# A change to a kernel

A Trainium2 kernel in raw Bass. Each change is traced through the code before it is run; then its result is given, and at the end why.

## The inputs

From the reference program:

~~~python
D_MODEL = 2048
BATCH = 1
SEQ = 256
DEPTH = 2
CHUNK = 64
EPS = 1e-6
D_MIX = D_MODEL
D_LRU = D_MIX // 2
LRU_BLOCKS = 16
LRU_BLOCK = D_LRU // LRU_BLOCKS
CONV_WIDTH = 4
LRU_C = 8.0
HEAD_DIM = 64
N_Q_HEADS = (D_MIX - D_LRU) // HEAD_DIM
N_KV_HEADS = 2
Q_PER_KV = N_Q_HEADS // N_KV_HEADS
Q_DIM = N_Q_HEADS * HEAD_DIM
KV_DIM = N_KV_HEADS * HEAD_DIM
IN_COLS = 2 * D_LRU + Q_DIM + 2 * KV_DIM
WINDOW = 128
WINDOW_CHUNKS = WINDOW // CHUNK
S5_GROUP = 16
S5_GROUPS = D_MODEL // S5_GROUP
S5_STATE = 64
D_FF = 4 * D_MODEL
N_EVEN = (DEPTH + 1) // 2
N_ODD = DEPTH // 2
NEG_INF = -1e30
kernel_name = "hybrid_rglru_swa_sink_s5_trunk"
~~~

The reference program's inputs, by name, type and shape:

~~~text
x: float32 [1, 256, 2048]
mix_norm_e: float32 [1, 2048]
w_in_e: float32 [1, 2048, 3328]
conv_w: float32 [1, 4, 1024]
conv_b: float32 [1, 1024]
lru_wa: float32 [1, 16, 64, 64]
lru_ba: float32 [1, 1024]
lru_wx: float32 [1, 16, 64, 64]
lru_bx: float32 [1, 1024]
lru_lambda: float32 [1, 1024]
q_gain: float32 [1, 64]
k_gain: float32 [1, 64]
sinks: float32 [1, 16]
w_out_e: float32 [1, 2048, 2048]
mix_norm_o: float32 [1, 2048]
s5_lam_re: float32 [1, 128, 64]
s5_lam_im: float32 [1, 128, 64]
s5_log_step: float32 [1, 128]
s5_b_re: float32 [1, 128, 64, 16]
s5_b_im: float32 [1, 128, 64, 16]
s5_c_re: float32 [1, 128, 16, 64]
s5_c_im: float32 [1, 128, 16, 64]
s5_d: float32 [1, 2048]
w_glu: float32 [1, 2048, 4096]
ffn_norm: float32 [2, 2048]
w_up: float32 [2, 2048, 8192]
w_down: float32 [2, 8192, 2048]
~~~

## The kernel

This version passes the check below. Parts that the changes do not touch are left out, as marked.

~~~python
from contextlib import ExitStack, contextmanager
import math
import concourse.bass as bass
from concourse import mybir
F32 = mybir.dt.float32
F32R = mybir.dt.float32r
ACT = mybir.ActivationFunctionType
ALU = mybir.AluOpType
AX = mybir.AxisListType
P = 128
D = 2048
L = 256
# ... lines 13 to 23 left out
FF = 4 * D
QTR = FF // D
UK = 4
NU = KC // UK
TW = 2 * P
NT = 64
TPC = 4
SH = 16
CT = 4
NC4 = L // CT
NSLOT = 6
S_IN, S_OUT, S_DIR, S_COS, S_SIN, S_ALL = 0, 512, 1024, 1280, 1536, 2048
# ... lines 36 to 42 left out
V_ALONE = 13
# ... lines 44 to 50 left out
P_GLU = P_MLP0 + 16 * QTR
# ... lines 52 to 61 left out
    def __init__(self, sem, value=0):
        self.sem, self.start, self.count, self.seen = sem, value, 0, 0
# ... lines 64 to 78 left out
def trips(eng, n, *per_trip):
    entry = [t.value for t, _ in per_trip]
    seen = [t.seen for t, _ in per_trip]
    with eng.Fori(0, n) as i:
        for (t, k), at in zip(per_trip, entry):
            t.start, t.count = at + i * k, 0
        yield i
        for (t, k), was in zip(per_trip, seen):
            assert t.seen - was == k, (t.sem, t.seen - was, k)
    for (t, k), at, was in zip(per_trip, entry, seen):
        t.start, t.count, t.seen = at + n * k, 0, was + n * k
def trunk_kernel(nc, x, mix_norm_e, w_in_e, conv_w, conv_b, lru_wa, lru_ba, lru_wx, lru_bx, lru_lambda,
# ... lines 91 to 94 left out
    with ctx:
        def sb(name, shape, dt=F32, on=ctx):
            return on.enter_context(nc.sbuf_tensor(name, shape, dt))
        def sem(name):
            return ctx.enter_context(nc.semaphore(name))
# ... lines 100 to 102 left out
        xT = sb("xT", [P, KC, L])
# ... lines 104 to 118 left out
        with ExitStack() as o:
            xin = sb("xin", [P, 2, D], on=o)
# ... lines 121 to 171 left out
        ident = sb("ident", [P, P])
# ... lines 173 to 186 left out
        ps = ctx.enter_context(nc.psum_tensor("ps", [P, 4, 512], F32))
        px = ctx.enter_context(nc.psum_tensor("px", [P, 4, 512], F32))
# ... lines 189 to 215 left out
        pair_read = sem("pair_read")
        hid_ready = sem("hid_ready")
        op_hi = sem("op_hi")
        a1_ready = sem("a1_ready")
# ... lines 220 to 224 left out
        rms_var = sem("rms_var")
# ... lines 226 to 260 left out
        expd = sem("expd")
        probs = sem("probs")
        p_t = sem("p_t")
        p_copied = sem("p_copied")
        att_o = sem("att_o")
        d_zero = sem("d_zero")
        d_loaded = sem("d_loaded")
        ct_mm = sem("ct_mm")
        ct_ready = sem("ct_ready")
        bp_ready = sem("bp_ready")
        cti_ident = sem("cti_ident")
        win_ready = sem("win_ready")
        kd1_ready = sem("kd1_ready")
        k_mm = sem("k_mm")
        kx_ready = sem("kx_ready")
        wout_ready = sem("wout_ready")
        uc_ready = sem("uc_ready")
        pp_zero = sem("pp_zero")
        last_squares = sem("last_squares")
        half_done = sem("half_done")
        half_crossed = sem("half_crossed")
# ... lines 282 to 288 stand in the diff
        s5_rot = sem("s5_rot")
        s5_z = sem("s5_z")
        s5_rho = sem("s5_rho")
        s5_g = sem("s5_g")
        s5_p = sem("s5_p")
        s5_sum = sem("s5_sum")
        s5_y = sem("s5_y")
        s5_ge = sem("s5_ge")
        s5_hi = sem("s5_hi")
        zeroed = sem("zeroed")
        block = ctx.enter_context(nc.Block())
        braw = bc[:, 0].rearrange("p k (j h) -> p k j h", h=SH)
        craw = bc[:, 1].rearrange("p k (c n) -> p k c n", c=KC)
        kshift = bc.rearrange("p w k (c n) -> p (w k) c n", c=KC)
        kdir = stg.rearrange("p b (c n) -> p (b c) n", n=TPC * HD)
        identg = ident.rearrange("p (t g h) -> p g t h", t=TPC, g=2)
        W = [s5w[:, k, :] for k in range(20)]
        step, a, hb, tmp, s2, c2, ac, ea, th = W[:9]
        lre, lim = lcol[:, 0, :], lcol[:, 1, :]
        em1, mask, t1, t2_, sinb, cosb, X, Y = W[9:17]
        cr, ci, n2 = coef[:, 0, :], coef[:, 1, :], W[19]
        S = [ls[:, k, :] for k in range(6)]
        def steps_of(c):
            return slice(TPC * c, TPC * c + TPC)
        def win_bank():
            return px[:, 0:2, 0:4 * (HD + SH)].rearrange("p b (t n) -> p b t n", t=2)
        def ct_bank():
            return px[:, 2, 0:2 * HD].rearrange("p (k n) -> p k n", k=2)
        def ct_of(c, k):
            return cti[:, c % 2, :, k * (HD + SH):k * (HD + SH) + SH]
        def v_bank(c):
            bank = ps[:, 1] if c % 2 and c < V_ALONE else px[:, 0]
            return bank.rearrange("p (t k n) -> p t k n", t=TPC, k=2)
        def y_bank():
            return px[:, 2, 0:L].rearrange("p (t n) -> p t n", t=TPC)
        def rho_bank():
            return px[:, 1, :].rearrange("p (t k n) -> p t k n", t=TPC, k=2)
        def g_bank():
            return px[:, 3, :].rearrange("p (t k n) -> p t k n", t=TPC, k=2)
# ... lines 328 to 334 left out
            return slot_of(c)[:, S_COS:S_SIN].rearrange("p (t n) -> p t n", t=TPC).unsqueeze(2)\
                .to_broadcast([P, TPC, 2, NC4])
        def sin_of(c):
            return slot_of(c)[:, S_SIN:S_ALL].rearrange("p (t k n) -> p t k n", t=TPC, k=2)
        root18 = pb[0:NH, 0].rearrange("p n q -> p (n q)")[:, 0:L]
        def out_unit(u):
            return (u // 2, 2 + u % 2) if u < 8 else (u % 4, (u - 8) // 4)
        def out_banks(p):
            b = 2 * ((P_OUT + p) % 2)
            return ps[:, b:b + 2, :] if p < 2 else px[:, 2 * (p - 2):2 * (p - 2) + 2, :]
        def squares_of(j, c):
            return pt[:, j % 2].rearrange("p n q -> p (n q)")[:, c * L:c * L + L]
        def wide_root(half):
            return px[:, half // 2, (half % 2) * L:(half % 2) * L + L]
        def operands_behind(j):
            return ((0, 1), (2, 3), (4, 5, 6), (7,))[j]
        def inputs_beside(c):
            return {0: (6,), 1: (7, 8), 2: (9,), 3: (10, 11), 4: (12,), 5: (13, 14), 6: (15,)}.get(c, ())
        def sum_bank(n):
            return px[:, 0 if n == 3 else 3, 0:L]
        def prepared_at(c):
            return 4 + 41 * c // 15
        def wide(t, s):
            return t[:, s].rearrange("p (k a) n -> p k (a n)", k=2)
        def turned_x(b, h):
            return px[:, 2 * (b % 2) + h, :]
        def block_banks(g0, b):
            return 2 * ((g0 + b) % 2)
        def gain(col):
            return pcol[:, bass.ds(col, 1)]
        def double_pairs(eng, n_pairs, body, *per_pair, first=0, last=0):
            for j in range(first):
                body(j, j % 2)
            mid = (n_pairs - first - last) // 2
            if mid:
                with trips(eng, mid, *per_pair) as i:
                    body(i * 2 + first, 0)
                    body(i * 2 + (first + 1), 1)
            for j in range(n_pairs - last, n_pairs):
                body(j, j % 2)
        @block.sync
        def _(sp):
            def load_pair(g, wide, row0, col0, turn=0):
                for s in range(NU):
                    if not (isinstance(g, int) and g == 0):
                        sp.wait_ge(lo_split, (g - 1) * NU + (s + 1))
                    src = wide[bass.ds(row0 + (s + turn) % NU * UK * P, UK * P), bass.ds(col0, TW)]
                    sp.dma_start(raw[:, s], src.rearrange("(c p) n -> p c n", p=P)).then_inc(landed[s], 16)
            def load_block(g, src, row0, col0):
                for u in range(2 * NU):
                    sp.wait_ge(lo_split, (g - 1) * NU + (u + 1))
                    rows = src[bass.ds(row0 + u * 2 * P, 2 * P), bass.ds(col0, 512)]
                    sp.dma_start(wide(raw, u % NU), rows.rearrange("(c p) n -> p c n", p=P)).then_inc(landed[u % NU], 16)
            def load_mlp(g0, layer, quarters=QTR, blocks=False):
                with sp.Fori(0, quarters) as q:
                    with sp.Fori(0, 8) as j:
                        load_pair(q * 16 + j + g0, w_up[layer], 0, q * D + j * TW)
                    if blocks:
                        with sp.Fori(0, 4) as b:
                            load_block(q * 16 + b * 2 + (g0 + 8), w_down[layer], q * D, b * 512)
                    else:
                        with sp.Fori(0, 8) as j:
                            load_pair(q * 16 + j + (g0 + 8), w_down[layer], q * D, j * TW)
            def load_x(b):
                sp.dma_start(xin[:, :, bass.ts(b, 512)], x[0].rearrange("(a p) d -> p a d", p=P)[:, :, bass.ts(b, 512)])\
# ... lines 400 to 418 left out
            for k, w in enumerate((lru_wa, lru_wx)):
                for h in range(2):
                    half = slice(64 * h, 64 * h + 64)
# ... lines 422 to 433 left out
            load_mlp(P_MLP0, 0, QTR - 1)
            g = P_MLP0 + 16 * (QTR - 1)
            with sp.Fori(0, 8) as j:
                load_pair(j + g, w_up[0], 0, j * TW + (QTR - 1) * D)
            for j in range(2):
                load_pair(g + 8 + j, w_down[0], (QTR - 1) * D, j * TW)
# ... lines 440 to 449 left out
            for j in range(2, 8):
                load_pair(g + 8 + j, w_down[0], (QTR - 1) * D, j * TW)
# ... lines 452 to 494 left out
            g = P_MLP1 + 16 * (QTR - 1) + 8
            for b in range(3):
                sp.wait_ge(pair_read, g + 2 * (b + 1))
                sp.dma_start(frames[:, :, bass.ts(b, 512)], xin[:, :, bass.ts(b, 512)]).then_inc(out_stored, 16)
            for h in range(2):
                sp.wait_ge(pair_read, g + 7 + h)
                sp.dma_start(frames[:, h, bass.ts(3, 512)], xin[:, h, bass.ts(3, 512)]).then_inc(out_stored, 16)
            sp.wait_ge(out_stored, 16 * 5)
        @block.tensor
        def _(pe):
            mm = nc.tensor.matmul
            pe.wait_ge(consts, 1)
            pe.wait_ge(gain_loaded, 16)
            nc.tensor.transpose(px[:, 3, 0:KC], prow[0:KC, :], ident[0:KC, 0:KC]).then_inc(gain_t, 1)
            def channels_major(i):
                pe.wait_ge(x_loaded[i // 2], 16)
                if i >= 3:
                    pe.wait_ge(x_copied, i - 2)
                    pe.wait_ge(a1_ready, i - 2)
                for c in range(2):
                    for a in range(2):
                        last = nc.tensor.transpose(px[:, i % 3, c * L + a * P:c * L + a * P + P],
                                                   xin[:, a, bass.ts(2 * i + c, P)], ident[:, :])
                last.then_inc(xt_done, 1)
            def first_unit(u):
                s, h = divmod(u, 2)
                pe.wait_ge(lo_split, u + 1)
                pe.wait_ge(a1_ready, 2 * (s + 1))
                for t in range(2):
                    for c in range(UK):
                        k = s * UK + c
                        cols = slice(t * P, t * P + P)
                        mm(ps[:, 2 * h + t, :], Wh[:, u % NU, c, cols], A1[:, k, :], start=(k == 0), stop=False)
# ... lines 528 to 534 stand in the diff
                        k = 2 * u + c
                        high = A2[:, k, h * P:h * P + P]
                        low = A2[:, k, L + h * P:L + h * P + P]
                        to = ps[:, d + h, :]
                        mm(to, high, wide(Wh, u % NU)[:, c], start=(k == 0), stop=False)
                        mm(to, high, wide(Wl, u % NU)[:, c], start=False, stop=False)
                        last = mm(to, low, wide(Wh, u % NU)[:, c], start=False, stop=(k == KC - 1))
                    return last
# ... lines 543 to 550 stand in the diff
                if by_halves:
                    last.then_inc(half_done, 1)
                    for u in range(NU, 2 * NU):
                        products(u, 1).then_inc(unit_done, 1)
            def pair(g, d, A, ready=None, base=0, per_unit=0, turn=0, beside=None, freed=None):
                b = 2 * d
                if freed is not None:
                    pe.wait_ge(pair_read, freed)
                elif not (isinstance(g, int) and g < 2):
                    pe.wait_ge(pair_read, g - 1)
                for s in range(NU):
                    pe.wait_ge(lo_split, g * NU + (s + 1))
                    if ready is not None:
                        pe.wait_ge(ready, base + per_unit * (s + 1))
                    for t in range(2):
                        for c in range(UK):
                            n = s * UK + c
                            k = (n + turn * UK) % KC
                            cols = slice(t * P, t * P + P)
                            mm(ps[:, b + t, :], Wh[:, s, c, cols], A[:, k, :], start=(n == 0), stop=False)
                            last = mm(ps[:, b + t, 0:L], Wl[:, s, c, cols], A[:, k, 0:L], start=False, stop=(n == KC - 1))
# ... lines 572 to 574 left out
            def halved_pair(g, d, A):
                pe.wait_ge(pair_read, g - 1)
                for t, s in ((0, 0), (0, 1), (0, 2), (1, 0), (1, 1), (0, 3), (1, 2), (1, 3)):
                    if t == 0:
                        pe.wait_ge(lo_split, g * NU + (s + 1))
                    for c in range(UK):
                        k = s * UK + c
                        cols = slice(t * P, t * P + P)
                        mm(ps[:, 2 * d + t, :], Wh[:, s, c, cols], A[:, k, :], start=(k == 0), stop=False)
                        last = mm(ps[:, 2 * d + t, 0:L], Wl[:, s, c, cols], A[:, k, 0:L],
# ... lines 585 to 593 left out
            def parameters():
                pe.wait_ge(gain_ready, 1)
                pe.wait_ge(par_loaded, 16 * N_PAR)
                row = px[:, 3]
                nc.tensor.transpose(row[:, 0:N_PCOL], prow[:, :], ident[0:N_PCOL, 0:N_PCOL])
                nc.tensor.transpose(row[:, 120:120 + N_PCOL2], prow2[:, :], ident[0:N_PCOL2, 0:N_PCOL2])
                nc.tensor.transpose(row[:, 146:146 + P], lrow[:, :], ident[:, :])
# ... lines 601 to 623 left out
            for a in range(2):
                last = mm(sum_bank(1)[:, bass.ts(a, P)], ones[:, :], sq[:, a, 0:P], start=True, stop=True)
            last.then_inc(rms_sum, 1)
            def head_sums(j):
                pe.wait_ge(qk_sq, j + 1)
                for c in range(2 if j < 4 else 1):
                    i = 2 * j + c
                    last = mm(px[0:NH, 3, L:2 * L], hsel[:, 16 - 2 * i:16 - 2 * i + NH], squares_of(j, c),
# ... lines 632 to 639 left out
            def values():
                for w in range(3):
                    last = nc.tensor.transpose(px[:, 2, w * P:w * P + P], kvT[:, 1, w * CH:w * CH + P], ident[:, :])
                last.then_inc(v_t, 1)
            def widen(i, half):
                return mm(px[:, half // 2, (half % 2) * L:(half % 2) * L + L],
                          rsel[:, 2 * i:2 * i + 2, :].rearrange("p h n -> p (h n)"), root_parts[:, :],
                          start=True, stop=True)
            def scores(i):
# ... lines 649 to 653 left out
                for n in range(NCH):
                    for h in range(2):
                        half = slice(64 * h, 64 * h + 64)
                        k0 = max(n - 1, 0) * CH
                        nk = P if n else CH
                        last = mm(px[half, i % 2, n * P:n * P + nk], qT[half, i, n * CH:n * CH + CH],
                                  kd[half, i // 4, k0:k0 + nk], start=True, stop=True)
                last.then_inc(scored, 1)
            def transpose_probs(i):
# ... lines 663 to 665 left out
                for n in range(NCH):
                    nk = P if n else CH
                    last = nc.tensor.transpose(px[0:nk, 2, n * P:n * P + P], pb[:, i % 2, n, 0:nk], ident[:, :])
                last.then_inc(p_t, 1)
            def weigh_values(i):
# ... lines 671 to 673 left out
                for n in range(NCH):
                    for h in range(2):
                        nk = P if n else CH
                        last = mm(px[64 * h:64 * h + 64, 3, n * CH:n * CH + CH],
# ... lines 678 to 680 left out
            def gates(c):
# ... lines 682 to 687 left out
                for k in range(2):
                    last = mm(px[:, c % 2, k * L:k * L + L], wax[:, k, c, :], xc[:, c, :], start=True, stop=True)
# ... lines 690 to 716 left out
            for u in range(4 * NU):
                p, s = out_unit(u)
                if u == 0:
                    pe.wait_ge(pair_read, P_OUT - 1)
                if u == 2:
                    pe.wait_ge(pair_read, P_OUT)
# ... lines 723 to 728 left out
                for t in range(2):
                    for c in range(UK):
                        k = s * UK + c
                        cols = slice(t * P, t * P + P)
# ... lines 733 to 736 left out
            for j in range(4):
                pair(P_OUT + 4 + j, (P_OUT + j) % 2, A2, freed=P_OUT + 1 + j if j < 2 else None)
# ... lines 739 to 747 left out
            def s5_rows_and_kernels(c):
# ... lines 749 to 755 left out
                for t in range(TPC):
                    for k in range(2):
                        for g in range(2):
                            own = slice(64 * g, 64 * g + 64)
# ... lines 760 to 772 left out
            def mlp(g0, a1_at, a1_unit, a2_at, norm, hook):
                def up(j, d, q=0, quarter0=True):
                    pair(q * 16 + j + g0, (g0 + d) % 2, A1, a1_ready, a1_at, a1_unit)
                    if quarter0 and isinstance(j, int) and j == 0:
                        channel_sum(norm)
                def down(j, d, q=0):
                    pair(q * 16 + j + (g0 + 8), (g0 + d) % 2, A2, a2_ready, q * 8 + a2_at, 2)
                for q in range(QTR - 1):
# ... lines 781 to 786 left out
                for j in range(8):
                    up(j, j % 2, QTR - 1, False)
                for j in range(7):
                    down(j, j % 2, QTR - 1)
                halved_pair((QTR - 1) * 16 + 7 + (g0 + 8), (g0 + 7) % 2, A2)
            mlp(P_MLP0, 8, 2, 16, 2, prepare)
            def s5_in(c):
                pe.wait_ge(us_ready, c + 1)
                pe.wait_ge(rows_loaded[c % NSLOT], 16 * (c // NSLOT + 1))
                if c == 1:
                    pe.wait_ge(pair_read, P_GLU)
# ... lines 798 to 801 left out
                for t in range(TPC):
                    for k in range(2):
                        for g in range(2):
                            own = slice(64 * g, 64 * g + 64)
# ... lines 806 to 809 left out
            def s5_out(c):
# ... lines 811 to 814 left out
                for t in range(TPC):
                    for g in range(2):
                        own = slice(64 * g, 64 * g + 64)
                        mm(y_bank()[own, t, :], direct[own, t], us[own, c, t, :], start=True, stop=False)
                    for k in range(2):
                        for g in range(2):
                            own = slice(64 * g, 64 * g + 64)
# ... lines 822 to 825 left out
            def position_sum(squares, first, last):
                for j in range(CT):
                    done = mm(sum_bank(3)[:, 0:NC4], comb[:, (CT - j) % CT:(CT - j) % CT + P], squares[:, j::CT],
                              start=first and j == 0, stop=last and j == CT - 1)
# ... lines 830 to 837 left out
            pe.wait_ge(rms_var, 3)
            def glu_piece(n):
                u, t = divmod(n, 2)
                s, d = glu_unit(u)
                if n == 0:
                    pe.wait_ge(pair_read, P_GLU)
# ... lines 844 to 848 left out
                for c in range(UK):
                    k = s * UK + c
                    cols = slice(t * P, t * P + P)
                    mm(ps[:, 2 * d + t, :], Wh[:, u % NU, c, cols], A2[:, k, :], start=(k == 0), stop=False)
                    last = mm(ps[:, 2 * d + t, 0:L], Wl[:, u % NU, c, cols], A2[:, k, 0:L],
                              start=False, stop=(k == KC - 1))
                if t == 1:
                    last.then_inc(unit_done, 1)
            s5_in(0)
            s5_in(1)
            for c in range(1, KC):
                if c + 1 < KC:
                    s5_in(c + 1)
                if c >= 2:
                    s5_out(c - 2)
                if c >= 10:
                    glu_piece(c - 10)
            s5_out(KC - 2)
            glu_piece(6)
            s5_out(KC - 1)
            for n in range(7, 4 * NU):
                glu_piece(n)
# ... lines 871 to 894 stand in the diff
            fn = nc.scalar.activation
            act.dma_start(prow[0:KC, :], mix_norm_e[0].rearrange("(c p) -> c p", p=P)).then_inc(gain_loaded, 16)
            hi = Tally(op_hi)
            xf = Tally(x_final)
            hid = Tally(hid_ready)
            var = Tally(rms_var)
            root = Tally(rms_root)
            gate = Tally(gated)
            act.preload_act_table(ACT.Copy)
            def split(g, s):
                act.wait_ge(landed[s], (g + 1) * 16)
                if not (isinstance(g, int) and g == 0):
                    act.wait_ge(unit_done, (g - 1) * NU + (s + 1))
                fn(Wh[:, s], raw[:, s], ACT.Copy).then_inc(hi_split, 1)
            def cross_terms(d, banks=None):
                banks = ps[:, 2 * d:2 * d + 2, :] if banks is None else banks
                fn(cross[:, d], banks[:, :, L:2 * L], ACT.Copy).then_inc(crossed, 1)
            def pair(g, d, nxt=True, before=None, beside=None, late=0):
                if nxt:
                    for s in range(NU - late):
# ... lines 915 to 917 left out
                if before:
                    before()
# ... lines 920 to 927 left out
            def operand_from_x(j, col):
                xf.wait(act)
                for c in range(2):
                    last = fn(A1[:, bass.ds(j * 2 + c, 1), 0:L], xT[:, bass.ds(j * 2 + c, 1), :], ACT.Copy,
                              scale=gain(j * 2 + (col + c)))
                hi.inc(last)
            act.wait_ge(gain_ready, 1)
            for i in range(KC // 2):
                act.wait_ge(xt_done, i + 1)
                src = px[:, i % 3, :].rearrange("p (c t) -> p c t", c=2)
                fn(xT[:, 2 * i:2 * i + 2, :], src, ACT.Copy).then_inc(x_copied, 1)
                for c in range(2):
                    last = fn(A1[:, 2 * i + c, 0:L], src[:, c], ACT.Copy, scale=gain(G_MIX0 + 2 * i + c))
                hi.inc(last)
# ... lines 942 to 944 left out
            for a in range(2):
                if a:
                    act.wait_ge(x_squares, a)
                fn(la.rearrange("p c t -> p (c t)"), xin[:, a, :], ACT.Square, accum_out=xsq[:, a:a + 1]).then_inc(x_squares, 1)
# ... lines 949 to 968 left out
            def softmax_exp(i):
# ... lines 970 to 973 left out
                for n in range(NCH):
                    nk = P if n else CH
                    fn(pb[:, d, n, 0:nk], px[:, d, n * P:n * P + nk], ACT.Exp, bias=am[:, d, 1, n:n + 1],
                       scale=HD ** -0.5, accum_out=am[:, d, 2, n:n + 1])
                fn(am[:, d, 3, :], am[:, d, 1, :], ACT.Exp, bias=scol[:, NT + i:NT + i + 1]).then_inc(expd, 1)
            def copy_probs(i):
                d = i % 2
                act.wait_ge(p_t, i + 1)
                fn(pt[0:64, d, 0, :], px[0:64, 2, 0:P], ACT.Copy)
                fn(pt[:, d, 1:NCH, :], px[:, 2, P:NCH * P].rearrange("p (n q) -> p n q", n=NCH - 1), ACT.Copy)\
                    .then_inc(p_copied, 1)
            def attended(i):
# ... lines 986 to 988 left out
                hi.inc(fn(A2[:, LC + i, 0:L], px[:, 3, 0:L], ACT.Copy))
# ... lines 990 to 992 left out
            def gates(c):
                act.wait_ge(gates_mm, c + 1)
                fn(lr[:, c], px[:, c % 2, 0:L], ACT.Sigmoid, bias=pcol2[:, C_BA + c:C_BA + c + 1])
                fn(li[:, c], px[:, c % 2, L:2 * L], ACT.Sigmoid, bias=pcol2[:, C_BX + c:C_BX + c + 1])\
                    .then_inc(gates_sg, 1)
            def beside(n):
# ... lines 999 to 1001 left out
                if n == SLOT_Q:
                    act.wait_ge(kd_ready, 1)
                    fn(kd[64:P, 0, :], kvT[0:64, 0, :], ACT.Copy).then_inc(kd_moved, 1)
                    fn(kd[0:64, 1, :], kvT[64:P, 0, :], ACT.Copy).then_inc(kd_moved, 1)
# ... lines 1006 to 1030 left out
            def lru_high(h):
                act.wait_ge(lru_u, LC)
                for c in range(4 * h, 4 * h + 4):
                    act.wait_ge(lru_y, c + 1)
                    hi.inc(fn(A2[:, c, 0:L], gT[:, c], ACT.Copy))
# ... lines 1036 to 1057 left out
            for j in range(4):
                pair(P_OUT + 4 + j, (P_OUT + j) % 2, before=lambda: act.wait_ge(x_final, j + 3))
                for i in operands_behind(j):
                    operand_from_x(i, G_FF0)
            def half_cross_terms(d, n):
                act.wait_ge(half_done, n)
                fn(cross[:, d, 0], ps[:, 2 * d, L:2 * L], ACT.Copy).then_inc(half_crossed, 1)
            def rest_cross_terms(g, d):
                act.wait_ge(unit_done, (g + 1) * NU)
                fn(cross[:, d, 1], ps[:, 2 * d + 1, L:2 * L], ACT.Copy).then_inc(crossed, 1)
            def mlp(g0, hook, last_hook):
                def up(j, d, q=0, quarter0=True, beside=None):
                    pair(q * 16 + j + g0, (g0 + d) % 2, beside=beside,
                         before=rms if quarter0 and isinstance(j, int) and j == 0 else None)
                    hid.wait(act)
                    c = (g0 + d) % 2
                    hi.inc(fn(A2[:, bass.ds(j * 2, 2), 0:L], cross[:, c], ACT.Copy))
                def down(j, d, q=0, nxt=True, beside=None, late=0):
                    pair(q * 16 + j + (g0 + 8), (g0 + d) % 2, nxt=nxt, beside=beside, late=late)
                for q in range(QTR - 1):
# ... lines 1078 to 1081 left out
                double_pairs(act, 8, lambda j, d: up(j, d, QTR - 1, False), (hi, 2), (hid, 2))
                xf.skip(8 * (QTR - 1))
                for j in range(7):
                    down(j, j % 2, QTR - 1, beside=lambda s: last_hook(j, s))
                g, d = (QTR - 1) * 16 + 7 + (g0 + 8), (g0 + 7) % 2
# ... lines 1087 to 1093 left out
            def s5_c_columns(c):
# ... lines 1095 to 1098 left out
                for k, sign in enumerate((1.0, -1.0)):
                    last = fn(ct_of(c, k), ct_bank()[:, k].rearrange("p (t h) -> p t h", t=TPC), ACT.Copy, scale=sign)
                last.then_inc(ct_ready, 1)
            def s5_b_rows(c):
# ... lines 1103 to 1105 left out
                fn(stg[:, c % 2, S_IN:S_OUT].rearrange("p (b t n) -> p b t n", b=2, t=2),
                   win_bank()[:, :, :, SH:SH + 2 * HD], ACT.Copy).then_inc(win_ready, 1)
# ... lines 1108 to 1113 left out
            def scaled_input(j, s):
                if j >= 1 and s == 2:
# ... lines 1116 to 1121 left out
                    for k in range(2):
                        last = fn(uc[:, b, k], xT[:, 2 * i + k, :].rearrange("p (n j) -> p j n", j=CT), ACT.Copy,
# ... lines 1124 to 1129 left out
            def s5_decay(c):
                if c == 0:
                    fn(rho_bank()[:, :, :, 0], ones[:, 0:2 * TPC].rearrange("p (t k) -> p t k", t=TPC), ACT.Copy, scale=0.0)
                else:
                    act.wait_ge(s5_g, c)
                fn(rho_bank()[:, :, :, 1:NC4],
                   rho4[:, steps_of(c)].unsqueeze(2).unsqueeze(3).to_broadcast([P, TPC, 2, NC4 - 1]), ACT.Copy)\
# ... lines 1137 to 1142 left out
            def s5_high(c):
                act.wait_ge(y_loaded[c % 4], 16 * (c // 4 + 1))
                fn(A2[:, c, 0:L], yt[:, c % 4, :], ACT.Copy).then_inc(s5_hi, 1)
# ... lines 1146 to 1165 left out
            def glu_gate(j, c):
                act.wait_ge(pair_read, j + (P_GLU + 1))
                gate.inc(fn(cross[:, c], cross[:, c], ACT.Sigmoid))
                xf.wait(act)
                for k in range(2):
                    last = fn(A1[:, bass.ds(j + (k - 1), 1), 0:L], xT[:, bass.ds(j + (k - 1), 1), :], ACT.Copy,
                              scale=gain(j + (G_FF1 + k - 1)))
                hi.inc(last)
            def glu(j, d):
                c = (P_GLU + d) % 2
                pair(j + P_GLU, c)
                if d == 1:
                    glu_gate(j, c)
            split(P_GLU + 2, 0)
            split(P_GLU + 2, 1)
            act.wait_ge(unit_done, (P_GLU + 2) * NU - 1)
            cross_terms(P_GLU % 2)
            split(P_GLU + 2, 2)
            act.wait_ge(unit_done, (P_GLU + 2) * NU)
            cross_terms((P_GLU + 1) % 2)
            split(P_GLU + 2, 3)
            glu_gate(1, (P_GLU + 1) % 2)
            with trips(act, 7, (hi, 1), (xf, 1), (gate, 1)) as i:
                glu(i * 2 + 2, 0)
                glu(i * 2 + 3, 1)
            def token_mlp(g0):
                def up(j, d, q=0):
                    pair(q * 16 + j + g0, (g0 + d) % 2,
                         before=rms if isinstance(q, int) and q == 0 and isinstance(j, int) and j == 0 else None)
# ... lines 1195 to 1209 stand in the diff
                    double_pairs(act, 8, lambda j, d: up(j, d, q + 1), (hi, 2), (hid, 2))
                    downs(q + 1)
                double_pairs(act, 8, lambda j, d: up(j, d, QTR - 1), (hi, 2), (hid, 2))
                downs(QTR - 1, 7)
            token_mlp(P_MLP1)
        @block.vector
        def _(dve):
            tt, ts, stt = nc.vector.tensor_tensor, nc.vector.tensor_scalar, nc.vector.scalar_tensor_tensor
            seq = Tally(dve_seq)
            hi = Tally(op_hi)
            sums = Tally(rms_sum)
            root = Tally(rms_root)
            gate = Tally(gated)
            def link(ins):
                seq.inc(ins)
                seq.again(dve)
            def split(g, s):
                dve.wait_ge(hi_split, g * NU + (s + 1))
                tt(Wl[:, s], raw[:, s], Wh[:, s].bitcast(F32), ALU.subtract).then_inc(lo_split, 1)
            def parameters():
                dve.wait_ge(par_t, 1)
                row = px[:, 3]
# ... lines 1232 to 1236 left out
                link(nc.vector.tensor_reduce(idm[:, :], ident.rearrange("p (g h j) -> p j h g", g=2, j=CT)[:, CT - 1], AX.X,
# ... lines 1238 to 1241 left out
            nc.vector.tensor_copy(pcol[:, 0:KC], px[:, 3, 0:KC]).then_inc(gain_ready, 1)
            dve.wait_ge(gain_ready, 1)
            for i in range(KC // 2):
                hi.wait(dve)
                dve.wait_ge(x_copied, i + 1)
                src = px[:, i % 3, :].rearrange("p (c t) -> p c t", c=2)
# ... lines 1248 to 1251 left out
                last.then_inc(a1_ready, 1)
# ... lines 1253 to 1264 left out
            def rms():
                sums.wait(dve)
                ts(nv[:, :], sum_bank(sums.value), 1.0 / D, EPS, ALU.mult, ALU.add).then_inc(rms_var, 1)
# ... lines 1268 to 1270 left out
            def pair(g, d, nxt=True, before=None, beside=None, dest=None, late=0, after=None):
# ... lines 1272 to 1276 left out
                if before:
                    before()
                evict(g, d, dest, after=after)
            def evict(g, d, dest=None, banks=None, after=None):
                dve.wait_ge(crossed, g + 1 if after is None else after)
                banks = ps[:, 2 * d:2 * d + 2, :] if banks is None else banks
                tt(cross[:, d] if dest is None else dest, banks[:, :, 0:L], cross[:, d], ALU.add).then_inc(pair_read, 1)
                dve.wait_ge(pair_read, g + 1)
# ... lines 1285 to 1287 left out
            def residual(j, d):
                xs = xT[:, bass.ds(j * 2, 2), :]
                tt(xs, xs, cross[:, d], ALU.add).then_inc(x_final, 1)
            def operand_from_x(j, col):
                hi.wait(dve)
                for c in range(2):
                    k = bass.ds(j + c, 1)
                    last = stt(A1[:, k, L:2 * L], xT[:, k, :], gain(j + (col + c)), A1[:, k, 0:L].bitcast(F32),
                               ALU.mult, ALU.subtract)
                last.then_inc(a1_ready, 1)
# ... lines 1298 to 1337 left out
            for half in range(2):
                ts(sq[:, half, 0:P], ident[:, :], xsq[:, half:half + 1], None, ALU.mult).then_inc(squared, 4)
# ... lines 1340 to 1356 left out
            def softmax_max(i):
                d = i % 2
                dve.wait_ge(scored, i + 1)
                s = px[:, d, :].rearrange("p (n k) -> p n k", n=NCH)
# ... lines 1361 to 1372 left out
            def attended(i):
                hi.wait(dve)
                tt(A2[:, LC + i, L:2 * L], px[:, 3, 0:L], A2[:, LC + i, 0:L].bitcast(F32), ALU.subtract)\
# ... lines 1376 to 1378 left out
            def beside(n):
                if n == SLOT_SUM:
                    dve.wait_ge(qk_sum, 5)
                    ts(nv[0:NH, :], px[0:NH, 3, L:2 * L], 1.0 / HD, EPS, ALU.mult, ALU.add).then_inc(qk_var, 1)
                    dve.wait_ge(v_t, 1)
                    nc.vector.tensor_copy(vw[:, :, :], px[:, 2, 0:3 * P].rearrange("p (w n) -> p w n", w=3))\
# ... lines 1385 to 1429 left out
            def decay_gain(h):
                c = slice(4 * h, 4 * h + 4)
                dve.wait_ge(lru_sq, h + 1)
                stt(lt[:, c], la[:, c], 1.0, lt[:, c], ALU.add, ALU.mult).then_inc(lru_m2, 1)
            def lru_input(h):
                c = slice(4 * h, 4 * h + 4)
# ... lines 1436 to 1446 left out
            def lru_low(h):
                for c in range(4 * h, 4 * h + 4):
                    hi.wait(dve)
# ... lines 1450 to 1481 left out
            def up(g0, j, d, q=0, quarter0=True, beside=None, after=None):
                c = (g0 + d) % 2
                pair(q * 16 + j + g0, c, beside=beside, after=after,
                     before=rms if quarter0 and isinstance(j, int) and j == 0 else None)
                link(tt(cross[:, c], cross[:, c], rs2, ALU.mult))
                stt(cross[:, c], cross[:, c], 0.0, cross[:, c], ALU.max, ALU.mult).then_inc(hid_ready, 1)
                hi.wait(dve)
                k = bass.ds(j * 2, 2)
                tt(A2[:, k, L:2 * L], cross[:, c], A2[:, k, 0:L].bitcast(F32), ALU.subtract).then_inc(a2_ready, 1)
            def mlp(g0, hook):
                def down(j, d, q=0, beside=None):
                    c = (g0 + d) % 2
                    pair(q * 16 + j + (g0 + 8), c, beside=beside)
                    residual(j, c)
                def halved_down(j, d):
                    c = (g0 + d) % 2
                    g = (QTR - 1) * 16 + j + (g0 + 8)
                    split(g + 1, 0)
                    split(g + 1, 1)
                    for h in range(2):
                        xs = xT[:, 2 * j + h, :]
                        dve.wait_ge(crossed if h else half_crossed, g + 1 if h else 1)
                        tt(cross[:, c, h], ps[:, 2 * c + h, 0:L], cross[:, c, h], ALU.add).then_inc(pair_read if h else half_read, 1)
                        dve.wait_ge(pair_read if h else half_read, g + 1 if h else 1)
                        tt(xs, xs, cross[:, c, h], ALU.add).then_inc(x_final if h else half_final, 1)
                        dve.wait_ge(x_final if h else half_final, 8 * QTR + 8 if h else 1)
                        tt(cross[:, c, h], xs, xs, ALU.mult).then_inc(last_squares, 1)
                for q in range(QTR - 1):
                    for j in range(8):
                        up(g0, j, j % 2, q, q == 0, beside=lambda s: hook(q * 16 + j, s))
                    for j in range(8):
                        down(j, j % 2, q, beside=lambda s: hook(q * 16 + 8 + j, s))
                double_pairs(dve, 8, lambda j, d: up(g0, j, d, QTR - 1, False), (hi, 2), (seq, 2))
                double_pairs(dve, 8, lambda j, d: halved_down(j, d) if isinstance(j, int) and j == 7 else down(j, d, QTR - 1),
                             last=2)
            def token_mlp(g0):
# ... lines 1518 to 1546 stand in the diff
                        dve.wait_ge(win_ready, c + 1)
                        dve.wait_ge(kd1_ready, c + 1)
                        to = kx[:, c].rearrange("p (b t h) -> p b t h", b=2, t=2)
                        diagonal = kd1[:, c % 2].rearrange("p (b t) h -> p b t h", b=2)
                        link(tt(to, win_bank()[:, :, :, 0:SH], diagonal, ALU.add))
                        tt(to, win_bank()[:, :, :, SH + 2 * HD:2 * SH + 2 * HD], to, ALU.add).then_inc(kx_ready, 1)
            mlp(P_MLP0, prepare)
            sums.wait(dve)
            ts(nv[:, 0:NC4], sum_bank(3)[:, 0:NC4], 1.0 / D, EPS, ALU.mult, ALU.add).then_inc(rms_var, 1)
            root.wait(dve)
            inv_root(nv[:, 0:NC4], rss[:, :], nw[:, 0:NC4], done=rss_ready)
            split(P_GLU, 2)
            split(P_GLU, 3)
            def s5_rotate(c):
                dve.wait_ge(s5_v, c + 1)
                dve.wait_ge(rest_loaded[c % NSLOT], 16 * (c // NSLOT + 1))
                if c >= 2:
                    dve.wait_ge(s5_z, c - 1)
                tt(ab[:, c % 2, 0], v_bank(c), cos_of(c), ALU.mult)
                tt(ab[:, c % 2, 1], v_bank(c), sin_of(c), ALU.mult).then_inc(s5_rot, 1)
            def s5_scan(c):
# ... lines 1568 to 1571 left out
                nc.vector.tensor_tensor_scan(px[:, 3, :], px[:, 1, :], zb[:, c % 2].rearrange("p t k n -> p (t k n)"),
# ... lines 1573 to 1586 left out
            def glu_gate(j, c):
                gate.wait(dve)
                link(tt(cross[:, c], cross[:, c], cross[:, 1 - c], ALU.mult))
                xs = xT[:, bass.ds(j - 1, 2), :].rearrange("p c (n i) -> p c i n", i=CT)
# ... lines 1591 to 1604 left out
            with trips(dve, 7, (hi, 1), (seq, 1), (gate, 1)) as i:
# ... lines 1606 to 1609 left out
        def _(pool):
            tt = nc.gpsimd.tensor_tensor
            seq = Tally(pool_seq)
            xf = Tally(x_final)
            def link(ins):
                seq.inc(ins)
                seq.again(pool)
            link(nc.gpsimd.memset(ident[:, :], 0.0))
# ... lines 1618 to 1623 left out
            nc.gpsimd.affine_select(out=ident[:, :], in_=ident[:, :], compare_op=ALU.not_equal, fill=1.0, base=0,
                                    pattern=[[-1, P]], channel_multiplier=1).then_inc(consts, 1)
            pool.wait_ge(consts, 1)
            def rows(col, src, n):
# ... lines 1628 to 1630 left out
            rows(G_MIX1, mix_norm_o[0], KC)
            rows(G_FF0, ffn_norm[0], KC)
            rows(G_FF1, ffn_norm[1], KC)
            rows(C_D, s5_d[0], KC)
            for k in range(4):
                rows(C_CW + k * LC, conv_w[0, k], LC)
            rows(C_CB, conv_b[0], LC)
# ... lines 1638 to 1648 left out
            link(nc.gpsimd.tensor_copy(rsel[:, :, :], ident[0:NP2, 0:NH].unsqueeze(2).to_broadcast([NP2, NH, HD])))
            link(nc.gpsimd.tensor_copy(root_parts[:, :], ident[0:NP2, P - 1:P].to_broadcast([NP2, L])))
            nc.gpsimd.tensor_copy(rsel[32:NP2], ident[32:NP2, 32:NP2].unsqueeze(2).to_broadcast([NH, NH, HD]))\
# ... lines 1652 to 1664 left out
            def ts(o, i, s, op):
                link(nc.gpsimd.tensor_scalar(o, i, s, None, op))
# ... lines 1667 to 1731 left out
            for j in range(4):
                c = slice(2 * j, 2 * j + 2)
# ... lines 1734 to 1741 left out
            def norm_squares(count, skip):
# ... lines 1743 to 1745 left out
                with trips(pool, KC // 2, (xf, 1), (seq, 1), (sqd, 1)) as i:
                    xf.wait(pool)
                    add_squares(xT[:, bass.ds(i * 2, 2), :])
# ... lines 1749 to 1781 left out
            for i in range(KC // 2):
                xf.wait(pool)
                add_squares(xT[:, 2 * i:2 * i + 2, :])
# ... lines 1785 to 1839 left out
            def c_powers(c):
# ... lines 1841 to 1844 left out
                to = stg[:, c % 2, S_OUT:S_DIR].rearrange("p (t k h i) -> p t k h i", t=TPC, k=2, i=CT)
# ... lines 1846 to 1849 left out
                tt(to[:, :, 0], t4[:, 0], t4[:, 1], ALU.add)
                tt(to[:, :, 1], t4[:, 2], t4[:, 3], ALU.subtract).then_inc(wout_ready, 1)
# ... lines 1852 to 1855 left out
            for g in range(2):
                own = slice(64 * g, 64 * g + 64)
                nc.gpsimd.tensor_copy(cti[own, :, :, SH:SH + HD].rearrange("p b t n -> p (b t) n"),
                                      ident[own, own].unsqueeze(1).to_broadcast([64, 2 * TPC, HD])).then_inc(cti_ident, 1)
# ... lines 1860 to 1894 left out
            xf.skip(8 * (QTR - 1))
            zero_squares()
            for i in range(KC // 2 - 1):
                xf.wait(pool)
                add_squares(xT[:, 2 * i:2 * i + 2, :])
# ... lines 1900 to 1957 left out
~~~

## The check

Each version is built for the chip and then run in the instruction-level simulator with its race detector on. The run must end, and the outputs must be finite and agree with the reference within bounds. A version can fail by a data race, a semaphore race, a deadlock, NaN or inf, wrong values, a read of memory that it has not written, or a refusal by the build. The simulator fills memory that was never written with NaN and refuses most reads of bytes that still belong to an earlier tile.

## Change 1, to the kernel above

~~~diff
--- before.py
+++ after.py
@@ -282,7 +282,7 @@
         half_read = sem("half_read")
         half_final = sem("half_final")
         x_turned = sem("x_turned")
-        x_moved = sem("x_moved")
+        x_added = sem("x_added")
         rss_ready = sem("rss_ready")
         us_ready = sem("us_ready")
         s5_v = sem("s5_v")
@@ -528,7 +528,7 @@
                         last = mm(ps[:, 2 * h + t, 0:L], Wl[:, u % NU, c, cols], A1[:, k, 0:L],
                                   start=False, stop=(k == KC - 1))
                 last.then_inc(unit_done, 1)
-            def token_block(g, d, at, freed, before=None, by_halves=False):
+            def token_block(g, d, at, freed, by_halves=False):
                 pe.wait_ge(pair_read, freed)
                 def products(u, h):
                     for c in range(2):
@@ -543,8 +543,6 @@
                 for u in range(2 * NU):
                     pe.wait_ge(lo_split, g * NU + (u + 1))
                     pe.wait_ge(a2_ready, at + (u + 1))
-                    if u == 0 and before:
-                        before()
                     last = products(u, 0)
                     if not by_halves or u < NU:
                         products(u, 1).then_inc(unit_done, 1)
@@ -871,24 +869,31 @@
             for g in range(P_GLU + 2, P_MLP1):
                 pair(g, g % 2, A2)
             def token_mlp(g0, a1_at, a1_unit, a2_at, norm):
-                def turn_x(b):
-                    if b >= 2:
-                        pe.wait_ge(x_moved, b - 1)
+                def turn_x(q):
+                    pe.wait_ge(a1_ready, a1_at + a1_unit * NU)
+                    if q >= 2:
+                        pe.wait_ge(x_added, q - 1)
                     for h in range(2):
                         for c in range(4):
-                            last = nc.tensor.transpose(turned_x(b, h)[:, c * P:c * P + P], xT[:, 4 * b + c, h * P:h * P + P],
-                                                       ident[:, :])
+                            for f in range(2):
+                                rows = slice(64 * f, 64 * f + 64)
+                                last = nc.tensor.transpose(turned_x(q, h)[:, c * P + 64 * f:c * P + 64 * f + 64],
+                                                           xT[rows, 4 * q + c, h * P:h * P + P], ident[rows, rows])
                     last.then_inc(x_turned, 1)
                 for q in range(QTR):
+                    if q:
+                        turn_x(q)
                     for j in range(8):
                         g = q * 16 + j + g0
                         pair(g, g % 2, A1, a1_ready, a1_at, a1_unit, freed=g - 2 if q and j == 0 else None)
                         if q == 0 and j == 0:
                             channel_sum(norm)
+                            pe.wait_ge(rms_var, 5)
+                            turn_x(0)
                     for b in range(4):
                         g = q * 16 + (g0 + 8 + 2 * b)
                         token_block(g, block_banks(g0, b), q * 8 + a2_at, g - 2 if b else g - 1,
-                                    before=(lambda: turn_x(b)) if q == 0 else None, by_halves=q == QTR - 1 and b == 3)
+                                    by_halves=q == QTR - 1 and b == 3)
             token_mlp(P_MLP1, 16, 2, 64, 4)
         @block.scalar
         def _(act):
@@ -1195,15 +1200,10 @@
                     hid.wait(act)
                     c = (g0 + d) % 2
                     hi.inc(fn(A2[:, bass.ds(j * 2, 2), 0:L], cross[:, c], ACT.Copy))
-                def move_x(b):
-                    act.wait_ge(x_turned, b + 1)
-                    fn(xin[:, :, bass.ts(b, 512)], px[:, 2 * (b % 2):2 * (b % 2) + 2, :], ACT.Copy).then_inc(x_moved, 1)
                 def downs(q, n=8):
                     for j in range(n):
                         for s in range(NU):
                             split(q * 16 + (g0 + 9 + j), s)
-                            if isinstance(q, int) and q == 0 and j % 2 == 0 and s == 1:
-                                move_x(j // 2)
                 double_pairs(act, 8, up, (hi, 2), (hid, 2), first=2)
                 downs(0)
                 with trips(act, QTR - 2, (hi, 8), (hid, 8)) as q:
@@ -1518,29 +1518,39 @@
                 def token_up(j, d, q=0):
                     up(g0, j, d, q, isinstance(q, int) and q == 0, after=q * 8 + j + (g0 + 1))
                 def block_read(b, h, q):
-                    to = xin[:, h, bass.ts(b, 512)]
-                    tt(to, ps[:, block_banks(g0, b) + h, :], to, ALU.add).then_inc(pair_read, 1)
+                    to, bank = xin[:, h, bass.ts(b, 512)], ps[:, block_banks(g0, b) + h, :]
+                    if q:
+                        tt(to, bank, to, ALU.add).then_inc(pair_read, 1)
+                    else:
+                        nc.vector.tensor_copy(to, bank).then_inc(pair_read, 1)
+                def add_x(q):
+                    dve.wait_ge(x_turned, q + 1)
+                    for h in range(2):
+                        to = xin[:, h, bass.ts(q, 512)]
+                        last = tt(to, turned_x(q, h), to, ALU.add)
+                    last.then_inc(x_added, 1)
                 def downs(q):
+                    if q:
+                        add_x(q)
                     for b in range(4):
                         g = q * 16 + (g0 + 8 + 2 * b)
-                        last = isinstance(q, int) and q == QTR - 1 and b == 3
+                        last = q == QTR - 1 and b == 3
                         for u in range(NU if last else 2 * NU):
                             split(g + 1 + u // NU, u % NU)
+                        if q and b == q:
+                            dve.wait_ge(x_added, q + 1)
                         if last:
                             dve.wait_ge(half_done, 2)
                             block_read(b, 0, q)
                         dve.wait_ge(unit_done, (g + 2) * NU)
-                        if isinstance(q, int) and q == 0:
-                            dve.wait_ge(x_moved, b + 1)
                         for h in range(1 if last else 0, 2):
                             block_read(b, h, q)
-                double_pairs(dve, 8, token_up, (hi, 2), (seq, 2), first=2)
-                downs(0)
-                with trips(dve, QTR - 2, (hi, 8), (seq, 8)) as q:
-                    double_pairs(dve, 8, lambda j, d: token_up(j, d, q + 1), (hi, 2), (seq, 2))
-                    downs(q + 1)
-                double_pairs(dve, 8, lambda j, d: token_up(j, d, QTR - 1), (hi, 2), (seq, 2))
-                downs(QTR - 1)
+                        if q == 0 and b == 0:
+                            dve.wait_ge(pair_read, g + 2)
+                            add_x(0)
+                for q in range(QTR):
+                    double_pairs(dve, 8, lambda j, d: token_up(j, d, q), (hi, 2), (seq, 2), first=0 if q else 2)
+                    downs(q)
             def prepare(n, s):
                 for c in range(KC):
                     if n == prepared_at(c) + 2 and s == 2:
~~~

### Trace

1. The hunks, in order.
 - Semaphore `x_moved` becomes `x_added`.
 - `token_block` loses `before` and the call of it.
 - PE `turn_x` waits for `a1_ready`, waits for `x_added` from q=2, and issues two 64-row transposes where it issued one of 128 rows. It touches `px`, `xT` and `ident`. It is now called once per quarter: for q=0 after `channel_sum`, otherwise before the ups.
 - ACT loses `move_x`.
 - DVE `block_read` copies at q=0 and adds after. `add_x` is new, on `px`, `xin` and `x_added`. The quarters are unrolled in Python.

2. `x_added` and `token_block`. The printed uses of `x_moved` (PE wait, ACT increment, DVE wait) all go. Whether left-out lines name it cannot be seen. The one printed `token_block` caller passes no `before`.

3. Can `pe.wait_ge(rms_var, 5)` hang? The S5 norm uses `sum_bank(3)` and is the fourth increment, which agrees with `pe.wait_ge(rms_var, 3)` standing ahead of it. Norm 4 makes the fifth. DVE does it in `before=rms` of up 0, after `rms_sum` from `channel_sum`, which PE has already issued. The splits of g0+1 beside it need only unit_done of g0, also already issued. PE can wait there safely.
 The `a1_ready` wait is 16+2*4=24, already reached by the last unit of pair g0.

4. Which banks does `turned_x(q, h)` give? q=0: 0,1; q=1: 2,3; q=2: 0,1; q=3: 2,3. Before turn 0, banks 0 and 1 held `v_bank` and `rho_bank`. Their DVE reads precede the rms instruction on DVE's strict FIFO, and PE waits for that instruction's increment. Bank 3 holds `sum_bank(4)`, read by the same instruction, so turn 1 is behind it. `y_bank` in bank 2 had its readers before A2 was complete for the GLU, and turn 1 comes later still.
 Turn 2 overwrites banks 0,1 only after `x_added`>=1, incremented by the second of `add_x(0)`'s reads. Turn 3 needs `x_added`>=2, from `add_x(1)`. No reader is overtaken.

5. Could the quarters deadlock? DVE q=0 copies block 0, waits `pair_read`>=g+2 with g=g0+8, and its own two reads supply that. Then `add_x(0)` needs `x_turned`>=1, issued during up 0. At q=1 PE turns with no `x_added` wait, does its ups, and DVE then adds block 1. At q=2 PE needs 1, at q=3 it needs 2, both given a quarter earlier or more. `add_x(3)` needs `x_turned`>=4, issued before the q=3 ups. Every wait has an earlier source.

6. Contents of `xin`. Block 1: copied at q=0, added by `add_x(1)` at q=1, then `dve.wait_ge(x_added, 2)` at b=1 before its block read. Block 3: add at q=3, wait for 4, then the half read. Block 0 at q=1 reads what `add_x(0)` wrote; a whole quarter of ups lies between, with `seq` and `pair_read` waits on later DVE instructions, and the queue is FIFO. The first touch of each block is `tensor_copy`, so nothing unwritten is read. Each block gets x once and four quarter products. Stores wait for final `pair_read` values incremented after the adds.

7. DVE loops. For q>=1 `first=0` gives four trips with `(hi, 2), (seq, 2)`, matching two ups per trip: each waits on hi once and links once. For q=0 `first=2` gives three. `after=q*8+j+(g0+1)` stays right with an integer q. `add_x` has one PSUM tensor input and one SBUF input, both starting at partition 0, so the one-PSUM-input limit and the quadrant rule are kept. The fp32 copy into SBUF is legal.

8. ACT. Removing `move_x` leaves its splits in the same order. No other `x_turned` consumer on ACT is shown, and `add_x` replaces it.

9. The changed transposes, q=0, h=0, c=0. f=0 takes `xT[0:64, 0, 0:128]` with `ident[0:64, 0:64]`, writing `px[:, 0, 0:64]`. f=1 takes `xT[64:128, 0, 0:128]` with `ident[64:128, 64:128]`, writing `px[:, 0, 64:128]`. Values: columns 64f to 64f+63 get channels 64f and up, which is the former result. The output is 128 partitions by 64 columns, and the start partitions of both operands agree.
 fp32 transposes with `first_mm` clear bits, not data, and nothing accumulates in these banks. The values close.

10. Are those two writes ordered? f=0 lies on array rows 0-63, f=1 on rows 64-127. The Trainium skill's page on TensorE says matmuls whose row groups differ run concurrently, starting about 4 ns apart. Both outputs cover partitions 0-127 of bank 0, all four quadrants. The page on PSUM says different row tiles cannot access one bank at the same time, that software must separate them, and that two such writes of one tiling mode into one bank × quadrant raise a collision. Each write here is 64 fp32 columns, above the four-column size measured to raise the error.

11. Does any line separate them? Inside `for f in range(2)` there is no wait and no increment; the only `.then_inc(x_turned, 1)` comes after all sixteen transposes of the quarter. Completion in program order does not keep the accesses apart in time. The f=1 of c=0 and f=0 of c=1 stand in the same relation, for all c, in banks 0 and 1, and again for q=1..3.
 By contrast, the printed 64-row products, such as `y_bank()[own, t, :]` with `direct[own, t]` and `scores` with `px[half, ...]`, send row half g to output partitions of half g, so their quadrants are disjoint. The old `turn_x` used all 128 rows, so successive transposes shared row groups. The new loop is the first printed place where two row halves write the same quadrants.

12. Weighing. Counts, waits, bank reuse and `xin` contents hold. The fault left is the unordered pair of PE writes from row tiles 0 and 64 into one bank and the same quadrants, met first at turn 0 of the token MLP on every schedule. If the checker models row-tile collisions, it should report a PSUM bank conflict; if it takes PE writes as ordered by the queue, the values are right and the version would pass. The forecast is a data race by bank conflict.

Verdict before the run: it fails with a data race (chance of passing: 36 in 100).

### Result

The version deadlocked.

~~~text
DeadlockException: Deadlock detected!
simulate(): machine quiescent with 14 timeline(s) still parked — deadlock:
  The program has branches, so an instruction said to be still to come may never run.
  Core 0: PE is stuck at I-9680 (EventSemaphore, just before kernel.py:880): rms_var (Sem159) is 4 and must be >= 5. Everything found on this core that adds to it has run; DVE I-18476 (TensorScalarPtr, kernel.py:1267) is the last in program order.
  Core 0: PL is stuck at I-21028 (EventSemaphore): barrier_Pool_Activatio
~~~

## Trying a fix

The message leaves PE at `rms_var` 4, waiting for 5, with every increment found on the core already run; its list is cut at the Pool barrier. The wait is the new `pe.wait_ge(rms_var, 5)` ahead of `turn_x(0)`. Step 3 took the S5 norm for the fourth increment. The printed norm numbers give another count: `mlp(P_MLP0, 8, 2, 16, 2, prepare)` has norm 2, `sum_bank(3)` feeds the S5 increment, which `pe.wait_ge(rms_var, 3)` awaits, and `token_mlp(P_MLP1, 16, 2, 64, 4)` has norm 4. So DVE's `rms()` in the token MLP makes the fourth and last increment. The repair must wait for 4: still behind DVE's read of `sum_bank(4)`, which protects the reused banks. A fifth increment would serve no norm; dropping the wait would lose that order.

~~~diff
--- before.py
+++ after.py
@@ -889,5 +889,5 @@
                         if q == 0 and j == 0:
                             channel_sum(norm)
-                            pe.wait_ge(rms_var, 5)
+                            pe.wait_ge(rms_var, 4)
                             turn_x(0)
                     for b in range(4):
~~~

DVE makes increment 4 after `channel_sum`, which PE has issued before this wait, so PE proceeds and the earlier bank readers are still behind. The new risk lies past the wait: `turn_x` has not run yet, and its 64-row transposes send row tiles 0 and 64 into the same bank and quadrants, as steps 10 and 11 say. A check that models row-tile collisions would refuse them; one that follows queue order would accept them. Chance of passing: 66 in 100.

The patched version failed with a data race.

~~~text
PsumBankConflict: PSUM bank conflict (core 0): PE WRITE(px) and the earlier PE WRITE(px) both use PSUM bank 4, partitions 0-31, and nothing orders them: the earlier instruction is PE instruction #7748 and engine PE is only synchronized with PE instructions through #7747. PSUM collision: two Tensor Engine matmuls from different row tiles (stationary operands at SBUF partitions 0 and 64, tiling mode 64x128) write the same PSUM bank quadrant (partitions 0-127 and 0-127) without ordering. The PE array runs different row tiles of one tiling mode concurrently; on trn2 this is NRT error 1004 (PSUM_COLLISION) at 4 or more fp32 columns per matmul and silently wrong sums at 1-2 columns. Order the two with a semaphore wait, or put them on different banks. (neuron-cc's scheduler fences such pairs, in a pass concourse does not run; Tile serializes the accesses to each PSUM bank.)
[cut]
~~~

### A second try, on top of the first

The first fault is gone: PE passed the `rms_var` wait, and the fault it hid, already found in steps 10 and 11, now shows. Bank 4 is `px` bank 0, since `ps` holds four banks. The message pairs stationary operands at partitions 0 and 64, which are `xT[rows, ...]` for f=0 and f=1 in `turn_x`. Both write partitions 0-127, so all four quadrants, with 64 columns each and no wait between #7747 and #7748's like. The change's `for f in range(2)` set this off. The repair needs one row tile per bank or a wait between every two writes. One 128-row transpose per c gives the former, with the same values and no new semaphore: only the split is undone, for all c, h and quarters. The message is cut at its end.

~~~diff
--- before.py
+++ after.py
@@ -876,8 +876,6 @@
                     for h in range(2):
                         for c in range(4):
-                            for f in range(2):
-                                rows = slice(64 * f, 64 * f + 64)
-                                last = nc.tensor.transpose(turned_x(q, h)[:, c * P + 64 * f:c * P + 64 * f + 64],
-                                                           xT[rows, 4 * q + c, h * P:h * P + P], ident[rows, rows])
+                            last = nc.tensor.transpose(turned_x(q, h)[:, c * P:c * P + P],
+                                                       xT[:, 4 * q + c, h * P:h * P + P], ident[:, :])
                     last.then_inc(x_turned, 1)
                 for q in range(QTR):
~~~

Every transpose now spans all 128 rows, so no two of them are on different row tiles, and the last one still raises `x_turned` for both banks. The wait for `rms_var` 4 stays. What remains untested is what follows: `add_x`, the reuse of banks in turns 2 and 3, and the order of `xin` reads and writes on DVE. Steps 4 to 6 found sources for all of these waits, so a pass is likely. Chance of passing: 84 in 100.

The patched version passed the check.

The pass confirms both repairs together in the simulator (the patched version was not run on a chip). Both faults are cured; the split into 64-row transposes is given up. "a wait between every two writes" is too strong: with f as the outer loop, waits are needed only where f changes. "dropping the wait would lose that order" is false: turn 0 writes only banks 0 and 1, and `pair_read` in pair g0 already orders their DVE readers; the `pair_read` wait of pair g0+2 orders the read of `sum_bank(4)` in bank 3 before turn 1. "no wait between #7747 and #7748's like" misreads the message: #7748 is the earlier of the two writes, and #7747 is only the last PE instruction with which PE is synchronized.

## Why change 1 failed

In the code, norm n makes the n-th increment of `rms_var`, so the turn may wait for at most 4. The increment of norm 1 stands in left-out lines; the message's value of 4, with every increment run, bears the count out. Before the change no such wait stood there: `turn_x` ran inside `token_block`, behind `a2_ready`. A chip would hang as well, since no increment remains.

The second rule: different row tiles of one tiling mode need separate banks or quadrants, or a wait or an explicit drain between them. The former 128-row transposes kept it.

The trace in hindsight. Step 3 went wrong. It took the S5 norm as the fourth increment and norm 4 as the fifth, and said this "agrees with `pe.wait_ge(rms_var, 3)` standing ahead of it". No list of increments was made. The wait for 3 stands after the definition of `position_sum` and before `s5_in(0)`, so it reads naturally as the wait for the S5 increment itself.

Step 3's "PE can wait there safely", step 5's "issued during up 0" and "Every wait has an earlier source", and step 12's "Counts, waits ... hold" fall with it. So does step 4's "PE waits for that instruction's increment": that increment is the fourth, and PE waited for a fifth.

Steps 10 and 11 hold: once the wait was right, the simulator refused the row tiles. For the change as made, which stopped before the first turn, step 12 is wrong that this is the fault left, that it is met on every schedule, and that a check by queue order would pass the version; the forecast of a data race fails too. The patched version sends all 128 rows in one transpose.

To carry over. When a change adds a wait with a literal count, list every increment of that semaphore that does not itself depend on the wait, and number them. The literal must not be above the last one, nor below the one whose order is needed.
